# A change to a kernel

A Trainium2 kernel in raw Bass. Each change is traced through the code before it is run; then its result is given, and at the end why.

## The inputs

From the reference program:

~~~python
D_MODEL = 1024
BATCH = 1
SEQ = 256
DEPTH = 1
DEC_BATCH = 1
DEC_SEQ = 1024
PAST_LEN = 128
GRID_W = 64
NA_HEADS = 8
NA_HEAD_DIM = 64
NA_WIDTH = NA_HEADS * NA_HEAD_DIM
NA_KH_MAX = 8
NA_KW = 16
HG_HEADS = 4
HG_HEAD_DIM = 128
HG_WIDTH = HG_HEADS * HG_HEAD_DIM
HG_CHUNK = 64
N_EXPERTS = 16
EC_FACTOR = 2
D_FF = 2 * D_MODEL
IN_WIDTH = 3 * NA_WIDTH + 5 * HG_WIDTH + 2 * D_MODEL
ALPHA = (2 * DEPTH) ** 0.25
BETA = (8 * DEPTH) ** -0.25
LN_EPS = 1e-5
RMS_EPS = 1e-6
NEG_BIG = -1e30
F_MIN = 1e-30
kernel_name = 'hybrid_na_hgrn2_ec_encoder'
_drawn_inputs = setup_inputs
def setup_inputs(seed: int = 0) -> dict:
    key = jax.random.key(seed)
    ks = jax.random.split(key, 21)
    nrm = lambda k, shape, s: jax.random.normal(k, shape, jnp.float32) * s
    return {
        'x_prompt': nrm(ks[0], (BATCH, SEQ, D_MODEL), 1.0),
        'x_sample': nrm(ks[1], (DEC_BATCH, DEC_SEQ, D_MODEL), 1.0),
        'ln_in_g': 1.0 + nrm(ks[2], (D_MODEL,), 0.02),
        'ln_in_b': nrm(ks[3], (D_MODEL,), 0.02),
        'w_in': nrm(ks[4], (DEPTH, D_MODEL, IN_WIDTH), D_MODEL ** -0.5),
        'na_rpb': nrm(ks[5], (DEPTH, NA_HEADS, 2 * NA_KH_MAX - 1, 2 * NA_KW - 1), 0.1),
        'hg_lb_fwd': nrm(ks[6], (DEPTH, HG_WIDTH), 0.1),
        'hg_lb_bwd': nrm(ks[7], (DEPTH, HG_WIDTH), 0.1),
        'hg_norm_g': 1.0 + nrm(ks[8], (DEPTH, HG_WIDTH), 0.02),
        'w_branch_na': nrm(ks[9], (DEPTH, NA_WIDTH, D_MODEL), NA_WIDTH ** -0.5),
        'w_branch_hg': nrm(ks[10], (DEPTH, HG_WIDTH, D_MODEL), HG_WIDTH ** -0.5),
        'w_out': nrm(ks[11], (DEPTH, D_MODEL, D_MODEL), BETA * D_MODEL ** -0.5),
        'ln1_g': 1.0 + nrm(ks[12], (DEPTH, D_MODEL), 0.02),
        'ln1_b': nrm(ks[13], (DEPTH, D_MODEL), 0.02),
        'w_router': nrm(ks[14], (DEPTH, D_MODEL, N_EXPERTS), D_MODEL ** -0.5),
        'w_gate_e': nrm(ks[15], (DEPTH, N_EXPERTS, D_MODEL, D_FF), D_MODEL ** -0.5),
        'w_up_e': nrm(ks[16], (DEPTH, N_EXPERTS, D_MODEL, D_FF), D_MODEL ** -0.5),
        'w_down_e': nrm(ks[17], (DEPTH, N_EXPERTS, D_FF, D_MODEL), BETA * D_FF ** -0.5),
        'ln2_g': 1.0 + nrm(ks[18], (DEPTH, D_MODEL), 0.02),
        'ln2_b': nrm(ks[19], (DEPTH, D_MODEL), 0.02),
    }
def setup_inputs(seed=0):
    import zlib
    import numpy as np
    out = dict(_drawn_inputs(seed))
    spreads = {}
    factors = {'ln_in_b': 2.685,
     'na_rpb': 8.0,
     'hg_norm_g': 8.0,
     'ln1_g': 2.685,
     'ln2_g': 8.401,
     'ln2_b': 8.245,
     'ln1_b': 3.423}
    for name, (base, spread) in spreads.items():
        noise = np.random.default_rng([zlib.crc32(name.encode()), seed]).standard_normal(out[name].shape)
        drawn = base * np.exp(spread * noise) if base else spread * noise
        out[name] = __import__('jax').numpy.asarray(drawn.astype(out[name].dtype))
    for name, factor in factors.items():
        out[name] = (out[name] * factor).astype(out[name].dtype)
    return out
~~~

## The kernel

This version passes the check below. Parts that the changes do not touch are left out, as marked.

~~~python
import math
from contextlib import ExitStack
import concourse.bass as bass
from concourse import mybir
F32 = mybir.dt.float32
F32R = mybir.dt.float32r
I32 = mybir.dt.int32
U32 = mybir.dt.uint32
U8 = mybir.dt.uint8
ACT = mybir.ActivationFunctionType
ALU = mybir.AluOpType
AX = mybir.AxisListType
P = 128
D = 1024
KD = D // P
SEQS = ((0, 256), (256, 1024))
T = 1280
NT = T // P
GRID_W = 64
NA_HEADS, NA_DIM = 8, 64
KH, KW = 8, 16
HG_HEADS = 4
NAW = NA_HEADS * NA_DIM
HGW = HG_HEADS * P
IN_W = 3 * NAW + 5 * HGW + 2 * D
COL_Q, COL_K, COL_V = 0, NAW, 2 * NAW
COL_HQ, COL_ZF, COL_ZB, COL_I, COL_G = (3 * NAW + n * HGW for n in range(5))
COL_GATE = 3 * NAW + 5 * HGW
NE = 16
CAPS = (2 * 256 // NE, 2 * 1024 // NE)
TOK = CAPS[0] + CAPS[1]
FF = 2 * D
# ... lines 33 to 39 left out
class Steps:
    def __init__(self, per):
        self.per, self.base, self.n = per, 0, 0
    def round(self, r):
        assert self.n in (0, self.per), (self.n, self.per)
# ... lines 45 to 48 left out
class Stage:
# ... lines 50 to 53 left out
    def sb(self, name, shape, dt=F32):
        return self.ctx.enter_context(self.nc.sbuf_tensor(f"{self.name}_{name}", shape, dt))
    def ps(self, name, shape, dt=F32):
        return self.ctx.enter_context(self.nc.psum_tensor(f"{self.name}_{name}", shape, dt))
    def sem(self, name):
        self.semaphores.append(self.nc.alloc_semaphore(f"{self.name}_{name}"))
        return self.semaphores[-1]
    def sems(self, name, n):
        return [self.sem(f"{name}{i}") for i in range(n)]
    def release(self):
        if self.semaphores:
            self.nc.clear_and_free_semaphores(self.semaphores)
            self.nc.all_engine_barrier()
# ... lines 67 to 84 stand in the diff
    with ExitStack() as ctx:
        s = Stage(nc, ctx, "const")
        zeroed, made = s.sem("zeroed"), s.sem("made")
# ... lines 88 to 95 left out
def stage_norm_in(nc, ident, x, g, b, xln, xT_hi, xT_lo):
    with ExitStack() as ctx:
        s = Stage(nc, ctx, "ln0")
        x_in = s.sb("x_in", [P, 2, D])
        y = s.sb("y", [P, 2, D])
        g_all, b_all = s.sb("g_all", [P, D]), s.sb("b_all", [P, D])
        stats, mv = s.sb("stats", [P, 2, 6]), s.sb("mv", [P, 2])
        rstd, veps, minus_half = s.sb("rstd", [P, 1]), s.sb("veps", [P, 1]), s.sb("mhalf", [P, 1])
        tp = [s.ps(f"tp{u}", [P, D]) for u in range(2)]
        consts_in = s.sem("consts_in")
        x_ready, x_read = s.sems("x_ready", 2), s.sems("x_read", 2)
        half_made, var_eps = s.sem("half_made"), s.sem("var_eps")
        var_ready, rstd_ready = s.sem("var_ready"), s.sem("rstd_ready")
        chain, y_ready = s.sem("chain"), s.sems("y_ready", 2)
        y_stored, y_turned = s.sems("y_stored", 2), s.sems("y_turned", 2)
        hi_done, lo_done = s.sem("hi_done"), s.sems("lo_done", 2)
        with nc.Block() as block:
            @block.sync
            def _(sp):
                sp.dma_start(g_all[:], rows_of(g, D)).then_inc(consts_in, 16)
                sp.dma_start(b_all[:], rows_of(b, D)).then_inc(consts_in, 16)
                with sp.Fori(0, NT // 2) as i:
                    for u in range(2):
                        sp.wait_ge(x_read[u], i)
                        sp.dma_start(x_in[:, u, :], x[bass.ds((2 * i + u) * P, P), :]).then_inc(x_ready[u], 16)
            @block.vector
            def _(dve):
                dve.wait_ge(consts_in, 32)
                step = Steps(8)
                with dve.Fori(0, NT // 2) as i:
                    step.round(i)
                    for u in range(2):
# ... lines 128 to 140 left out
                        nc.vector.tensor_scalar(y[:, u, :], x_in[:, u, :], mv[:, 0:1], rstd[:], ALU.subtract,
                                                ALU.mult).then_inc(x_read[u], 1)
                        dve.wait_ge(x_read[u], i + 1)
                        nc.vector.tensor_tensor(y[:, u, :], y[:, u, :], g_all[:], ALU.mult).then_inc(chain, 1)
                        dve.wait_ge(chain, step.next())
                        nc.vector.tensor_tensor(y[:, u, :], y[:, u, :], b_all[:], ALU.add).then_inc(y_ready[u], 1)
# ... lines 147 to 157 left out
            def _(pool):
                nc.gpsimd.memset(minus_half[:], -0.5).then_inc(half_made, 1)
                pool.wait_ge(half_made, 1)
                with pool.Fori(0, NT // 2) as i:
                    for u in range(2):
                        t = 2 * i + u
                        count = held(pool, t + 1)
                        pool.wait_ge(half_made, 1)
                        pool.wait_ge(var_ready, count)
                        nc.gpsimd.tensor_scalar(veps[:], mv[:, 1:2], LN_EPS, None, ALU.add).then_inc(var_eps, 1)
# ... lines 168 to 170 left out
                        pool.wait_ge(half_made, 1)
                        pool.wait_ge(y_ready[u], count)
                        pool.dma_start(xln[bass.ds(t * P, P), :], y[:, u, :]).then_inc(y_stored[u], 16)
                for u in range(2):
                    pool.wait_ge(y_stored[u], 16 * (NT // 2))
# ... lines 176 to 196 left out
def stage_project(nc, w_in, h, xT_hi, xT_lo, bias_on_pool):
    NB = 5
    with ExitStack() as ctx:
# ... lines 200 to 206 left out
        copied, stored = s.sems("copied", NB), s.sems("stored", NB)
        w_view = w_in.rearrange("(k p) n -> p k n", p=P)
        with nc.Block() as block:
# ... lines 210 to 221 left out
            def _(act):
                def split(j, u, uses):
                    act.wait_ge(slab_done[u], uses)
                    for v in range(2):
                        act.wait_ge(w_ready[v], 16 * j + 16)
                        nc.scalar.activation(w_hi[:, u, 4 * v:4 * v + 4, :], raw[:, v], ACT.Copy)\
                          .then_inc(hi_done[v], 1)
# ... lines 229 to 250 left out
            def _(dve):
                def split(j, u):
                    for v in range(2):
                        dve.wait_ge(hi_done[v], j + 1)
                        nc.vector.tensor_tensor(w_lo[:, u, 4 * v:4 * v + 4, :], raw[:, v],
                                                w_hi[:, u, 4 * v:4 * v + 4, :].bitcast(F32), ALU.subtract)\
                          .then_inc(lo_done[v], 1)
# ... lines 258 to 296 left out
def attention_items():
    items = []
    for first, tokens in SEQS:
        rows = tokens // GRID_W
# ... lines 301 to 319 left out
def bias_tables(nc, padded, table, sems):
    loaded, masked = sems
    W = 2 * GRID_W - 1
    def on_pool(pool):
# ... lines 324 to 332 left out
        for half in range(2):
            rows = table[half * GRID_W:(half + 1) * GRID_W].rearrange("p h n c -> p (h n) c")
# ... lines 335 to 345 left out
def stage_attention(nc, ident, h, table, aT):
# ... lines 347 to 352 left out
    with ExitStack() as ctx:
# ... lines 354 to 364 left out
        loaded, stored, slot_done = s.sems("loaded", 2), s.sems("stored", 2), s.sems("slot_done", 2)
# ... lines 366 to 372 left out
        with nc.Block() as block:
# ... lines 374 to 393 left out
            def _(pe):
# ... lines 395 to 404 left out
                def turn(g, n):
# ... lines 406 to 446 left out
            def _(dve):
# ... lines 448 to 465 left out
                def norm(g, n):
# ... lines 467 to 530 left out
def stage_recurrence(nc, ident, h, lb_fwd, lb_bwd, o):
# ... lines 532 to 535 left out
    R = 2 + LEVELS
    NL = 1 + LEVELS
    with ExitStack() as ctx:
# ... lines 539 to 549 left out
        S = s.sb("S", [P, 2, NT, P])
# ... lines 551 to 597 left out
        with nc.Block() as block:
# ... lines 599 to 742 left out
            def _(dve):
                SETUP = 6 + 3 * LEVELS
                step = Steps(SETUP)
# ... lines 746 to 760 left out
                dve.wait_ge(chain, step.next())
                for n in range(LEVELS):
                    m = P >> (n + 1)
                    nc.vector.tensor_scalar(below[:], xor_i[:], 2.0 * m, None, ALU.is_lt).then_inc(chain, 1)
                    dve.wait_ge(chain, step.next())
                    nc.vector.scalar_tensor_tensor(mask[:, n, :], xor_i[:], float(m), below[:], ALU.is_ge, ALU.mult)\
                      .then_inc(chain, 1)
                    dve.wait_ge(chain, step.next())
# ... lines 769 to 777 left out
                with dve.Fori(0, HG_HEADS) as hd:
# ... lines 779 to 781 left out
                    for n, (a, count) in enumerate(CHUNK_GROUPS):
                        dve.wait_ge(sg_done, hd * NG + n + 1)
# ... lines 784 to 786 left out
                    for d in range(2):
                        dve.wait_ge(z_read, hd * 2 * NG + NG * (d + 1))
                        one_less, low = omlb[:, d, bass.ds(hd, 1)], lb[:, d, bass.ds(hd, 1)]
                        nc.vector.tensor_scalar(k[:, d], k[:, d], one_less, None, ALU.mult).then_inc(chain, 1)
                        count_of.next()
                        nc.vector.tensor_scalar(f[:, d], f[:, d], one_less, low, ALU.mult, ALU.add).then_inc(chain, 1)
# ... lines 793 to 804 left out
                    def differences(r):
                        if r >= 2:
                            wait_slot(dve, hd, r)
                            to, a, b = exponents(r)[3]
                            nc.vector.tensor_tensor(to, a, b, ALU.subtract).then_inc(dve_d, 1)
                    def weights(r):
# ... lines 811 to 813 left out
                        if r < 2:
                            nc.vector.tensor_tensor(y, y, k[:, r], ALU.mult).then_inc(w_ready, 1)
                            return
                        m = P >> (r - 1)
                        for side in range(2):
                            part = halves(chunked(y), m, side)
                            last = nc.vector.tensor_tensor(part, part, halves(chunked(k[:, side]), m, side), ALU.mult)
                        last.then_inc(w_ready, 1)
                    def gather(n):
                        for g, (a, count) in enumerate(CHUNK_GROUPS):
# ... lines 824 to 829 left out
                            else:
                                products = held(dve, (hd * NL + n) * NG + g + 1)
                                before = held(dve, (hd * NL + n - 1) * NG + g + 1)
# ... lines 833 to 837 left out
                    def states():
                        dve.wait_ge(dec_done, hd + 1)
                        steps = 0
                        for n, (d, a, count) in enumerate(ki_groups):
                            dve.wait_ge(ds_mm, hd * 2 * NG + n + 1)
                            order = list(range(a, a + count))
                            for c in order if d == 0 else reversed(order):
# ... lines 845 to 848 left out
                                add = sp_ps[n % 2][:, (c - a) * P:(c - a + 1) * P]
                                if c in (starts, ends)[d]:
                                    nc.vector.tensor_copy(S[:, d, to, :], add).then_inc(s_made, 1)
                                else:
                                    nc.vector.scalar_tensor_tensor(S[:, d, to, :], S[:, d, c, :], decay[:, d, c:c + 1],
                                                                   add, ALU.mult, ALU.add).then_inc(s_made, 1)
# ... lines 855 to 868 left out
def stage_mix(nc, ident, h, aT, o, norm_g, w_na, w_hg, mix):
    KB = NAW // P
    with ExitStack() as ctx:
        s = Stage(nc, ctx, "mix")
        wraw = s.sb("wraw", [P, KB, D])
        w_hi, w_lo = s.sb("w_hi", [P, 2, KB, D], F32R), s.sb("w_lo", [P, 2, KB, D], F32R)
        a_in, o_in, g_in = s.sb("a_in", [P, 2, KB, P]), s.sb("o_in", [P, 2, HGW]), s.sb("g_in", [P, 2, HGW])
# ... lines 876 to 894 stand in the diff
            def _(sp):
                for b, w in enumerate((w_na, w_hg)):
                    sp.wait_ge(w_lo_done, b)
                    sp.dma_start(wraw[:], w.rearrange("(k p) n -> p k n", p=P)).then_inc(w_in, 16)
                    if b == 0:
# ... lines 900 to 926 stand in the diff
                pool.wait_ge(norm_in, 16)
                pool.wait_ge(half_made, 1)
                def prepare(t, u, r):
                    pool.wait_ge(sg_done, t + 1)
                    nc.gpsimd.tensor_tensor(gg[:, u], g_in[:, u], sg[:, u], ALU.mult).then_inc(gg_half, 1)
                    pool.wait_ge(gg_half, t + 1)
                    nc.gpsimd.tensor_tensor(gg[:, u], gg[:, u], norm_all[:], ALU.mult).then_inc(gg_done, 1)
                    count = held(pool, t + 1)
                    pool.wait_ge(half_made, 1)
                    pool.wait_ge(ss_done, count)
                    nc.gpsimd.tensor_scalar(ss[:, u], ss[:, u], 1.0 / P, RMS_EPS, ALU.mult, ALU.add)\
                      .then_inc(var_done, 1)
                    pool.wait_ge(var_done, t + 1)
                    nc.gpsimd.tensor_tensor(rstd[:, u], ss[:, u], mhalf[:], ALU.pow).then_inc(rstd_done, 1)
                def add(t, u, r):
                    pool.wait_ge(stored[u], 16 * r)
                    for x in range(2):
                        if x == 0:
                            pool.wait_ge(prod_done, t + 1)
                        else:
                            pool.wait_ge(used[u], r + 1)
                        last = nc.gpsimd.tensor_tensor(out[:, u, x * 512:(x + 1) * 512], prod[:, u, x, 0],
                                                       prod[:, u, x, 1], ALU.add)
                    last.then_inc(out_done, 1)
                    count = held(pool, t + 1)
# ... lines 952 to 958 stand in the diff
            def _(dve):
                for b in range(2):
                    dve.wait_ge(w_hi_done, b + 1)
# ... lines 962 to 995 stand in the diff
                def turn(t, u, r):
                    pe.wait_ge(oh_done, t + 1)
                    for k in range(KB):
                        last = nc.tensor.transpose(tp[u][:, k * P:(k + 1) * P], oh[:, u, k * P:(k + 1) * P], ident[:])
# ... lines 1000 to 1006 stand in the diff
                            pe.wait_ge(prod_done, t)
                        else:
                            pe.wait_ge(used[1 - u], r + u)
                        for b in range(2):
                            for k in range(KB):
                                hi, lo = act_hi[:, u, b, k, :], act_lo[:, u, b, k, :]
                                nc.tensor.matmul(acc[x][b][:], hi, w_hi[:, b, k, cols], start=(k == 0), stop=False)
# ... lines 1014 to 1021 stand in the diff
        wraw = s.sb("wraw", [P, 4, D])
        w_hi, w_lo = s.sb("w_hi", [P, KD, D], F32R), s.sb("w_lo", [P, KD, D], F32R)
        wr = s.sb("wr", [P, KD, NE])
        g_all, b_all = s.sb("g_all", [P, D]), s.sb("b_all", [P, D])
        mix_in, x_in = s.sb("mix_in", [P, 2, D]), s.sb("x_in", [P, 2, D])
        m_hi, m_lo = s.sb("m_hi", [P, 2, KD, P], F32R), s.sb("m_lo", [P, 2, KD, P], F32R)
        x1_sb, y_sb = s.sb("x1_sb", [P, 2, D]), s.sb("y_sb", [P, 2, D])
# ... lines 1029 to 1033 left out
        tp, tx = s.ps("tp", [P, D]), s.ps("tx", [P, D])
        acc = [s.ps(f"acc{x}", [P, 512]) for x in range(2)]
        lg, at = s.ps("lg", [P, NE]), s.ps("at", [NE, P])
        w_in, w_hi_done, w_lo_done, small_in = (s.sem(n) for n in ("w_in", "w_hi_done", "w_lo_done", "small_in"))
        x_read = s.sems("x_read", 2)
        loaded, stored_x, stored_y = s.sems("loaded", 2), s.sems("stored_x", 2), s.sems("stored_y", 2)
        (m_turned, m_hi_done, m_lo_done, acc_done, summed, chain, var_ready, var_eps, rstd_ready, centred, x1_done,
         y_done, x1_turned, x1_copied, lg_done, maxed, exp_done, inverted, aff_done, aff_turned, aff_copied,
         half_made) = (s.sem(n) for n in (
             "m_turned", "m_hi_done", "m_lo_done", "acc_done", "summed", "chain", "var_ready", "var_eps",
             "rstd_ready", "centred", "x1_done", "y_done", "x1_turned", "x1_copied", "lg_done", "maxed", "exp_done",
             "inverted", "aff_done", "aff_turned", "aff_copied", "half_made"))
        w_view = w_out.rearrange("(k p) n -> p k n", p=P)
        with nc.Block() as block:
            @block.sync
            def _(sp):
                for v in range(2):
                    sp.wait_ge(w_lo_done, v)
                    sp.dma_start(wraw[:], w_view[:, 4 * v:4 * v + 4, :]).then_inc(w_in, 16)
                    if v == 0:
                        sp.dma_start(wr[:], w_router.rearrange("(k p) e -> p k e", p=P)).then_inc(small_in, 16)
                        sp.dma_start(g_all[:], rows_of(g, D)).then_inc(small_in, 16)
                        sp.dma_start(b_all[:], rows_of(b, D)).then_inc(small_in, 16)
                def load(t, u, r):
                    sp.wait_ge(x_read[u], r)
# ... lines 1059 to 1065 stand in the diff
                    act.wait_ge(w_in, 16 * v + 16)
                    nc.scalar.activation(w_hi[:, 4 * v:4 * v + 4], wraw[:], ACT.Copy).then_inc(w_hi_done, 1)
                def split(t, u, r):
                    act.wait_ge(m_turned, t + 1)
                    for x in range(2):
                        last = nc.scalar.activation(m_hi[:, u, 4 * x:4 * x + 4],
                                                    tp[:, x * 512:(x + 1) * 512].rearrange("p (k c) -> p k c", k=4),
                                                    ACT.Copy)
                    last.then_inc(m_hi_done, 1)
                def scale(t, u, r):
                    act.wait_ge(x1_done, t + 1)
                    act.wait_ge(stored_y[u], 16 * r)
                    nc.scalar.activation(y_sb[:, u], x1_sb[:, u], ACT.Copy, scale=ALPHA).then_inc(y_done, 1)
                def route(t, u, r):
                    act.wait_ge(x1_turned, t + 1)
                    for x in range(2):
                        last = nc.scalar.activation(x1T[:, 4 * x:4 * x + 4],
                                                    tx[:, x * 512:(x + 1) * 512].rearrange("p (k c) -> p k c", k=4),
                                                    ACT.Copy)
# ... lines 1085 to 1091 stand in the diff
                pool.wait_ge(half_made, 1)
                def norm(t, u, r):
                    count = held(pool, t + 1)
                    pool.wait_ge(half_made, 1)
                    pool.wait_ge(var_ready, count)
                    nc.gpsimd.tensor_scalar(veps[:], mv[:, 1:2], LN_EPS, None, ALU.add).then_inc(var_eps, 1)
                    pool.wait_ge(var_eps, t + 1)
                    nc.gpsimd.tensor_tensor(rstd[:], veps[:], mhalf[:], ALU.pow).then_inc(rstd_ready, 1)
                    rows = bass.ds(t * P, P)
                    pool.wait_ge(x1_done, t + 1)
                    pool.dma_start(x1[rows, :], x1_sb[:, u]).then_inc(stored_x[u], 16)
                    count = held(pool, t + 1)
# ... lines 1104 to 1110 stand in the diff
            @block.vector
            def _(dve):
                for v in range(2):
                    dve.wait_ge(w_hi_done, v + 1)
                    nc.vector.tensor_tensor(w_lo[:, 4 * v:4 * v + 4], wraw[:],
                                            w_hi[:, 4 * v:4 * v + 4].bitcast(F32), ALU.subtract)\
                      .then_inc(w_lo_done, 1)
                dve.wait_ge(small_in, 48)
                def split(t, u, r):
                    dve.wait_ge(m_hi_done, t + 1)
                    for x in range(2):
                        last = nc.vector.tensor_tensor(m_lo[:, u, 4 * x:4 * x + 4],
                                                       tp[:, x * 512:(x + 1) * 512].rearrange("p (k c) -> p k c", k=4),
                                                       m_hi[:, u, 4 * x:4 * x + 4].bitcast(F32), ALU.subtract)
                    last.then_inc(m_lo_done, 1)
                def norm(t, u, r):
                    for x in range(2):
                        cols = slice(x * 512, (x + 1) * 512)
                        dve.wait_ge(acc_done, 2 * t + x + 1)
                        nc.vector.scalar_tensor_tensor(x_in[:, u, cols], x_in[:, u, cols], ALPHA, acc[x][:],
                                                       ALU.mult, ALU.add).then_inc(summed, 1)
# ... lines 1132 to 1134 left out
                    count = held(dve, 3 * t + 2)
# ... lines 1136 to 1142 left out
                    nc.vector.tensor_scalar(x1_sb[:, u], x_in[:, u], mv[:, 0:1], rstd[:], ALU.subtract, ALU.mult)\
                      .then_inc(x_read[u], 1)
                    dve.wait_ge(x_read[u], r + 1)
                    nc.vector.tensor_tensor(x1_sb[:, u], x1_sb[:, u], g_all[:], ALU.mult).then_inc(chain, 1)
                    dve.wait_ge(chain, 3 * t + 3)
                    nc.vector.tensor_tensor(x1_sb[:, u], x1_sb[:, u], b_all[:], ALU.add).then_inc(x1_done, 1)
                def route(t, u, r):
                    dve.wait_ge(lg_done, t + 1)
                    nc.vector.tensor_reduce(nmax[:], lg[:], AX.X, ALU.max, negate=True).then_inc(maxed, 1)
                    dve.wait_ge(exp_done, t + 1)
                    nc.vector.reciprocal(inv[:], total[:]).then_inc(inverted, 1)
                    dve.wait_ge(inverted, t + 1)
# ... lines 1155 to 1161 stand in the diff
                def turn(t, u, r):
                    pe.wait_ge(loaded[u], 32 * r + 32)
                    pe.wait_ge(m_lo_done, t)
# ... lines 1165 to 1167 left out
                def product(t, u, r):
                    pe.wait_ge(m_lo_done, t + 1)
                    for x in range(2):
# ... lines 1171 to 1177 left out
                        last.then_inc(acc_done, 1)
                def route(t, u, r):
# ... lines 1180 to 1186 left out
                    for k in range(KD):
                        last = nc.tensor.matmul(lg[:], x1T[:, k, :], wr[:, k, :], start=(k == 0), stop=(k == KD - 1))
                    last.then_inc(lg_done, 1)
# ... lines 1190 to 1196 stand in the diff
        best, at, at_f = s.sb("best", [NE, TOK]), s.sb("at", [NE, TOK], U32), s.sb("at_f", [NE, TOK])
        tp = s.ps("tp", [P, 2, 2, NE])
        cleared, chain, found, turned, made = (s.sem(n) for n in ("cleared", "chain", "found", "turned", "made"))
        first_slot = (0, CAPS[0])
        with nc.Block() as block:
# ... lines 1202 to 1206 left out
            def _(dve):
                steps = 0
                for n, (start, count) in enumerate(SEQS):
# ... lines 1210 to 1225 left out
                for n, (start, _) in enumerate(SEQS):
                    cols = slice(first_slot[n], first_slot[n] + CAPS[n])
                    nc.vector.tensor_scalar(at_f[:, cols], at[:, cols], float(start), None, ALU.add).then_inc(found, 1)
                dve.wait_ge(turned, 1)
                dve.wait_ge(cleared, 2)
                for n in range(2):
                    nc.vector.tensor_copy(gates[n][:], tp[0:CAPS[n], n, 0, :]).then_inc(made, 1)
# ... lines 1233 to 1242 left out
def stage_experts(nc, ident, x1, w_gate, w_up, w_down, gates, picks, y):
# ... lines 1244 to 1246 left out
    CP, CS = CAPS
    with ExitStack() as ctx:
# ... lines 1249 to 1261 left out
        w_ready = s.sems("w_ready", RING)
        gate_mm, up_mm, down_mm = s.sems("gate_mm", 2), s.sems("up_mm", 2), s.sems("down_mm", SLICES)
        silu_done, hdn_made, down_copied = s.sems("silu_done", 2), s.sems("hdn_made", 2), s.sems("down_copied", 2)
        gathered, in_turned, in_read = s.sem("gathered"), s.sem("in_turned"), s.sem("in_read")
        out_turned, out_read, added = s.sem("out_turned"), s.sem("out_read"), s.sem("added")
        at_ready = s.sem("at_ready")
# ... lines 1268 to 1273 left out
        with nc.Block() as block:
# ... lines 1275 to 1289 left out
            def _(pool):
                def gather(e):
                    for n in range(2):
                        nc.gpsimd.tensor_copy(at_in[n][:], picks[n][:, bass.ds(e, 1)]).then_inc(at_ready, 1)
# ... lines 1294 to 1300 left out
                with pool.Fori(0, NE) as e:
                    pool.wait_ge(in_turned, 3 * e + 3)
                    pool.wait_ge(added, 32 * e)
                    for n in range(2):
                        nc.gpsimd.tensor_copy(at_out[n][:], picks[n][:, bass.ds(e, 1)]).then_inc(at_ready, 1)
# ... lines 1306 to 1311 left out
                    for n, src in enumerate((out_p, out_s)):
                        pool.indirect_dma_start(y, bass.IndirectOffsetOnAxis(at_out[n][:], 0), src[:], None,
                                                compute_op=ALU.add).then_inc(added, 16)
# ... lines 1315 to 1317 left out
            def _(pe):
# ... lines 1319 to 1333 left out
                def turn_out(e):
                    for j in range(4):
# ... lines 1336 to 1339 left out
                        part, b = (slice(0, CS), slice(CS, TOK))[j % 2], 1 - j % 2
# ... lines 1341 to 1394 left out
            def _(dve):
# ... lines 1396 to 1404 left out
                with dve.Fori(0, NE) as e:
                    for n in range(UNITS):
# ... lines 1407 to 1411 left out
                        nc.vector.tensor_tensor(hdn[:, 2 * n:2 * n + 2, :], sil[:, b], up_ps[b][:], ALU.mult)\
# ... lines 1413 to 1415 left out
                    for j in range(4):
# ... lines 1417 to 1419 left out
                        nc.vector.tensor_scalar(to[:, half], turn_ps[x][0:CAPS[x], :], gates[x][:, bass.ds(e, 1)], None,
                                                ALU.mult).then_inc(out_read, 1)
def stage_norm_out(nc, y, g, b, out):
    with ExitStack() as ctx:
        s = Stage(nc, ctx, "ln2")
        x_in, x_out = s.sb("x_in", [P, 2, D]), s.sb("x_out", [P, 2, D])
        g_all, b_all = s.sb("g_all", [P, D]), s.sb("b_all", [P, D])
        stats, mv, veps, rstd, mhalf = (s.sb(n, sh) for n, sh in (
            ("stats", [P, 2, 2, 6]), ("mv", [P, 2, 2]), ("veps", [P, 2]), ("rstd", [P, 2]), ("mhalf", [P, 1])))
        consts_in, half_made, var_eps, chain, var_ready = (s.sem(n) for n in (
            "consts_in", "half_made", "var_eps", "chain", "var_ready"))
        rstd_ready, x_ready, x_read, out_ready, stored = (s.sems(n, 2) for n in (
            "rstd_ready", "x_ready", "x_read", "out_ready", "stored"))
        with nc.Block() as block:
            @block.sync
            def _(sp):
                sp.dma_start(g_all[:], rows_of(g, D)).then_inc(consts_in, 16)
                sp.dma_start(b_all[:], rows_of(b, D)).then_inc(consts_in, 16)
# ... lines 1438 to 1444 stand in the diff
                    dve.wait_ge(x_ready[u], 16 * r + 16)
                    for x in range(2):
                        nc.vector.bn_stats(stats[:, u, x, :], x_in[:, u, x * 512:(x + 1) * 512]).then_inc(chain, 1)
                    count = held(dve, 2 * t + 2)
# ... lines 1449 to 1451 left out
                def shift(t, u, r):
                    dve.wait_ge(out_ready[u], 2 * r + 1)
                    nc.vector.tensor_tensor(x_out[:, u], x_out[:, u], b_all[:], ALU.add).then_inc(out_ready[u], 1)
                def centre(t, u, r):
                    dve.wait_ge(stored[u], 16 * r)
                    dve.wait_ge(var_ready, t + 1)
                    dve.wait_ge(rstd_ready[u], r + 1)
# ... lines 1459 to 1465 stand in the diff
                pool.wait_ge(half_made, 1)
                pool.wait_ge(consts_in, 32)
                def invert(t, u, r):
                    count = held(pool, t + 1)
                    pool.wait_ge(half_made, 1)
                    pool.wait_ge(var_ready, count)
                    nc.gpsimd.tensor_scalar(veps[:, u:u + 1], mv[:, u, 1:2], LN_EPS, None, ALU.add).then_inc(var_eps, 1)
                    pool.wait_ge(var_eps, t + 1)
                    nc.gpsimd.tensor_tensor(rstd[:, u:u + 1], veps[:, u:u + 1], mhalf[:], ALU.pow)\
                      .then_inc(rstd_ready[u], 1)
# ... lines 1476 to 1488 stand in the diff
          w_gate, w_up, w_down, ln2_g, ln2_b, out):
    def scratch(name, shape):
        return nc.dram_tensor(name, shape, F32).ap()
    xln, h, aT, o = scratch("xln", [T, D]), scratch("h", [T, IN_W]), scratch("aT", [NAW, T]), scratch("o", [T, HGW])
    mix, x1, y = scratch("mix", [T, D]), scratch("x1", [T, D]), scratch("y", [T, D])
    padded = nc.dram_tensor("padded", [NA_HEADS * (2 * KH - 1), GRID_W, 2 * GRID_W - 1], F32)
    with ExitStack() as ctx:
# ... lines 1496 to 1498 left out
        with ExitStack() as bias:
            b = Stage(nc, bias, "bias")
            table = b.sb("table", [P, NA_HEADS, NROW, GRID_W])
            with ExitStack() as front:
# ... lines 1503 to 1506 left out
                on_pool = [bias_pad(nc, rpb, padded.ap(), wide, f.sems("pad", 3)),
                           bias_tables(nc, padded, table, f.sems("table", 2))]
# ... lines 1509 to 1512 left out
        gates = [s.sb(f"gates{n}", [CAPS[n], NE]) for n in range(2)]
        picks = [s.sb(f"picks{n}", [CAPS[n], NE + 1], U32) for n in range(2)]
        with ExitStack() as routing:
            affT = Stage(nc, routing, "route").sb("affT", [NE, T])
            stage_out(nc, ident, mix, xln, w_out, ln1_g, ln1_b, w_router, x1, y, affT)
            stage_choose(nc, ident, affT, gates, picks)
        stage_experts(nc, ident, x1, w_gate, w_up, w_down, gates, picks, y)
# ... lines 1520 to 1542 left out
~~~

## The check

Each version is built for the chip and then run in the instruction-level simulator with its race detector on. The run must end, and the outputs must be finite and agree with the reference within bounds. A version can fail by a data race, a semaphore race, a deadlock, NaN or inf, wrong values, a read of memory that it has not written, or a refusal by the build. The simulator fills memory that was never written with NaN and refuses most reads of bytes that still belong to an earlier tile.

## Change 1, to the kernel above

~~~diff
--- before.py
+++ after.py
@@ -67,18 +67,19 @@
 def held(eng, count):
     return count if isinstance(count, int) else eng.to_reg(count)
 def in_steps(eng, parts):
-    def step(i, u, whole):
-        for n, part in enumerate(parts):
-            if whole or 0 <= 2 * i + u - n < NT:
-                part(2 * i + u - n, (u - n) % 2, i + (u - n) // 2)
-    assert len(parts) <= 3 and NT % 2 == 0
-    for u in range(2):
-        step(0, u, False)
-    with eng.Fori(1, NT // 2) as i:
+    last = max(lag for lag, _ in parts)
+    def step(i, u):
+        for lag, part in parts:
+            if not isinstance(i, int) or 0 <= 2 * i + u - lag < NT:
+                part(2 * i + u - lag, (u - lag) % 2, i + (u - lag) // 2)
+    first = (last + 1) // 2
+    for n in range(2 * first):
+        step(n // 2, n % 2)
+    with eng.Fori(first, NT // 2) as i:
         for u in range(2):
-            step(i, u, True)
-    for u in range(2):
-        step(NT // 2, u, False)
+            step(i, u)
+    for n in range(NT, NT + last):
+        step(n // 2, n % 2)
 def rows_of(vector_ap, n):
     return bass.AP(vector_ap.tensor, offset=vector_ap.offset, ap=[[0, P], [1, n]])
 def stage_consts(nc, ident):
@@ -876,19 +877,20 @@
         gates = s.sb("gates", [P, 2, 2, D])
         norm_all = s.sb("norm_all", [P, HGW])
         act_hi, act_lo = (s.sb(n, [P, 2, 2, KB, P], F32R) for n in ("act_hi", "act_lo"))
-        sg, gg, sq, oh = (s.sb(n, [P, 2, HGW]) for n in ("sg", "gg", "sq", "oh"))
+        sg, gg, sq, on, oh = (s.sb(n, [P, 2, HGW]) for n in ("sg", "gg", "sq", "on", "oh"))
         ss, rstd, mhalf = s.sb("ss", [P, 2, HG_HEADS]), s.sb("rstd", [P, 2, HG_HEADS]), s.sb("mhalf", [P, HG_HEADS])
         prod = s.sb("prod", [P, 2, 2, 2, 512])
         out = s.sb("out", [P, 2, D])
         tp = [s.ps(f"tp{u}", [P, 512]) for u in range(2)]
         acc = [[s.ps(f"acc{x}{b}", [P, 512]) for b in range(2)] for x in range(2)]
         w_in, w_hi_done, w_lo_done, norm_in = (s.sem(n) for n in ("w_in", "w_hi_done", "w_lo_done", "norm_in"))
-        loaded, stored = s.sems("loaded", 2), s.sems("stored", 2)
-        used, gates_done = s.sems("used", 2), s.sem("gates_done")
-        (sg_done, a_hi, a_lo, gg_half, gg_done, half_made, chain, ss_done, var_done, rstd_done, oh_done,
-         oh_turned, o_hi, o_lo, acc_done, prod_done) = (s.sem(n) for n in (
-             "sg_done", "a_hi", "a_lo", "gg_half", "gg_done", "half_made", "chain", "ss_done",
-             "var_done", "rstd_done", "oh_done", "oh_turned", "o_hi", "o_lo", "acc_done", "prod_done"))
+        loaded, gates_in, stored = s.sems("loaded", 2), s.sems("gates_in", 2), s.sems("stored", 2)
+        multiplied = s.sems("multiplied", 2)
+        formed, used, gates_done = s.sems("formed", 2), s.sems("used", 2), s.sem("gates_done")
+        (sg_done, a_hi, a_lo, gg_half, gg_done, half_made, squared, scaled, ss_done, var_done, rstd_done, oh_done,
+         oh_turned, o_hi, acc_done, prod_done) = (s.sem(n) for n in (
+             "sg_done", "a_hi", "a_lo", "gg_half", "gg_done", "half_made", "squared", "scaled", "ss_done",
+             "var_done", "rstd_done", "oh_done", "oh_turned", "o_hi", "acc_done", "prod_done"))
         out_done = s.sem("out_done")
         with nc.Block() as block:
             @block.sync
@@ -900,27 +902,34 @@
                         sp.dma_start(norm_all[:], rows_of(norm_g, HGW)).then_inc(norm_in, 16)
                 def load(t, u, r):
                     rows = bass.ds(t * P, P)
-                    sp.wait_ge(used[u], r)
+                    sp.wait_ge(formed[u], r)
                     sp.dma_start(a_in[:, u], aT[:, rows].rearrange("(k p) t -> p k t", p=P)).then_inc(loaded[u], 16)
                     sp.dma_start(o_in[:, u], o[rows, :]).then_inc(loaded[u], 16)
                     sp.dma_start(g_in[:, u], h[rows, COL_G:COL_G + HGW]).then_inc(loaded[u], 16)
-                    sp.dma_start(gates[:, u].rearrange("p b n -> p (b n)"), h[rows, COL_GATE:COL_GATE + 2 * D])\
-                      .then_inc(loaded[u], 16)
-                in_steps(sp, [load])
+                def load_gates(t, u, r):
+                    sp.wait_ge(used[u], r)
+                    sp.dma_start(gates[:, u].rearrange("p b n -> p (b n)"),
+                                 h[bass.ds(t * P, P), COL_GATE:COL_GATE + 2 * D]).then_inc(gates_in[u], 16)
+                in_steps(sp, [(0, load), (1, load_gates)])
             @block.scalar
             def _(act):
                 for b in range(2):
                     act.wait_ge(w_in, 16 * b + 16)
                     nc.scalar.activation(w_hi[:, b], wraw[:], ACT.Copy).then_inc(w_hi_done, 1)
                 def prepare(t, u, r):
-                    act.wait_ge(loaded[u], 64 * r + 64)
+                    act.wait_ge(loaded[u], 48 * r + 48)
+                    act.wait_ge(formed[u], r)
                     nc.scalar.activation(sg[:, u], g_in[:, u], ACT.Sigmoid).then_inc(sg_done, 1)
+                def form(t, u, r):
+                    act.wait_ge(multiplied[u], r)
                     nc.scalar.activation(act_hi[:, u, 0], a_in[:, u], ACT.Copy).then_inc(a_hi, 1)
-                    nc.scalar.activation(gates[:, u], gates[:, u], ACT.Sigmoid).then_inc(gates_done, 1)
                     act.wait_ge(oh_turned, t + 1)
                     nc.scalar.activation(act_hi[:, u, 1], tp[u][:].rearrange("p (k c) -> p k c", k=KB), ACT.Copy)\
                       .then_inc(o_hi, 1)
-                in_steps(act, [prepare])
+                def open_gates(t, u, r):
+                    act.wait_ge(gates_in[u], 16 * r + 16)
+                    nc.scalar.activation(gates[:, u], gates[:, u], ACT.Sigmoid).then_inc(gates_done, 1)
+                in_steps(act, [(0, prepare), (1, form), (2, open_gates)])
             @block.gpsimd
             def _(pool):
                 nc.gpsimd.memset(mhalf[:], -0.5).then_inc(half_made, 1)
@@ -952,7 +961,7 @@
                     pool.wait_ge(half_made, 1)
                     pool.wait_ge(out_done, count)
                     pool.dma_start(mix[bass.ds(t * P, P), :], out[:, u]).then_inc(stored[u], 16)
-                in_steps(pool, [prepare, add])
+                in_steps(pool, [(0, prepare), (3, add)])
                 for u in range(2):
                     pool.wait_ge(stored[u], 16 * (NT // 2))
             @block.vector
@@ -962,34 +971,40 @@
                     nc.vector.tensor_tensor(w_lo[:, b], wraw[:], w_hi[:, b].bitcast(F32), ALU.subtract)\
                       .then_inc(w_lo_done, 1)
                 def prepare(t, u, r):
-                    dve.wait_ge(loaded[u], 64 * r + 64)
-                    nc.vector.tensor_tensor(sq[:, u], o_in[:, u], o_in[:, u], ALU.mult).then_inc(chain, 1)
-                    dve.wait_ge(chain, 2 * t + 1)
+                    dve.wait_ge(loaded[u], 48 * r + 48)
+                    nc.vector.tensor_tensor(sq[:, u], o_in[:, u], o_in[:, u], ALU.mult).then_inc(squared, 1)
+                    dve.wait_ge(squared, t + 1)
                     nc.vector.tensor_reduce(ss[:, u], sq[:, u].rearrange("p (h c) -> p h c", c=P), AX.X, ALU.add)\
                       .then_inc(ss_done, 1)
+                def form(t, u, r):
                     dve.wait_ge(a_hi, t + 1)
                     nc.vector.tensor_tensor(act_lo[:, u, 0], a_in[:, u], act_hi[:, u, 0].bitcast(F32), ALU.subtract)\
                       .then_inc(a_lo, 1)
                     dve.wait_ge(rstd_done, t + 1)
-                    nc.vector.tensor_tensor(sq[:, u].rearrange("p (h c) -> p h c", c=P),
+                    nc.vector.tensor_tensor(on[:, u].rearrange("p (h c) -> p h c", c=P),
                                             o_in[:, u].rearrange("p (h c) -> p h c", c=P),
                                             rstd[:, u].unsqueeze(2).to_broadcast([P, HG_HEADS, P]), ALU.mult)\
-                      .then_inc(chain, 1)
-                    dve.wait_ge(chain, 2 * t + 2)
+                      .then_inc(scaled, 1)
+                    dve.wait_ge(scaled, t + 1)
                     dve.wait_ge(gg_done, t + 1)
-                    nc.vector.tensor_tensor(oh[:, u], sq[:, u], gg[:, u], ALU.mult).then_inc(oh_done, 1)
+                    nc.vector.tensor_tensor(oh[:, u], on[:, u], gg[:, u], ALU.mult).then_inc(oh_done, 1)
+                def split(t, u, r):
                     dve.wait_ge(o_hi, t + 1)
                     nc.vector.tensor_tensor(act_lo[:, u, 1], tp[u][:].rearrange("p (k c) -> p k c", k=KB),
-                                            act_hi[:, u, 1].bitcast(F32), ALU.subtract).then_inc(o_lo, 1)
+                                            act_hi[:, u, 1].bitcast(F32), ALU.subtract)\
+                      .then_inc(formed[u], 1)
                 def weigh(t, u, r):
                     dve.wait_ge(gates_done, t + 1)
                     for x in range(2):
-                        dve.wait_ge(acc_done, 2 * t + x + 1)
+                        if x == 0:
+                            dve.wait_ge(acc_done, t + 1)
+                        else:
+                            dve.wait_ge(multiplied[u], r + 1)
                         for b in range(2):
                             last = nc.vector.tensor_tensor(prod[:, u, x, b], acc[x][b][:],
                                                            gates[:, u, b, x * 512:(x + 1) * 512], ALU.mult)
                         last.then_inc(prod_done if x == 0 else used[u], 1)
-                in_steps(dve, [prepare, weigh])
+                in_steps(dve, [(0, prepare), (1, form), (3, weigh), (1, split)])
             @block.tensor
             def _(pe):
                 pe.wait_ge(w_lo_done, 2)
@@ -1000,7 +1015,7 @@
                     last.then_inc(oh_turned, 1)
                 def product(t, u, r):
                     pe.wait_ge(a_lo, t + 1)
-                    pe.wait_ge(o_lo, t + 1)
+                    pe.wait_ge(formed[u], r + 1)
                     for x in range(2):
                         cols = slice(x * 512, (x + 1) * 512)
                         if x == 0:
@@ -1014,8 +1029,8 @@
                                 nc.tensor.matmul(acc[x][b][:], hi, w_lo[:, b, k, cols], start=False, stop=False)
                                 last = nc.tensor.matmul(acc[x][b][:], lo, w_hi[:, b, k, cols], start=False,
                                                         stop=(k == KB - 1))
-                        last.then_inc(acc_done, 1)
-                in_steps(pe, [turn, product])
+                        last.then_inc(acc_done if x == 0 else multiplied[u], 1)
+                in_steps(pe, [(1, turn), (2, product)])
 def stage_out(nc, ident, mix, xln, w_out, g, b, w_router, x1, y, affT):
     with ExitStack() as ctx:
         s = Stage(nc, ctx, "out")
@@ -1059,7 +1074,7 @@
                     rows = bass.ds(t * P, P)
                     sp.dma_start(mix_in[:, u], mix[rows, :]).then_inc(loaded[u], 16)
                     sp.dma_start(x_in[:, u], xln[rows, :]).then_inc(loaded[u], 16)
-                in_steps(sp, [load])
+                in_steps(sp, [(0, load)])
             @block.scalar
             def _(act):
                 for v in range(2):
@@ -1085,7 +1100,7 @@
                     last.then_inc(x1_copied, 1)
                     act.wait_ge(maxed, t + 1)
                     nc.scalar.activation(aff[:], lg[:], ACT.Exp, bias=nmax[:], accum_out=total[:]).then_inc(exp_done, 1)
-                in_steps(act, [split, scale, route])
+                in_steps(act, [(0, split), (1, scale), (2, route)])
             @block.gpsimd
             def _(pool):
                 nc.gpsimd.memset(mhalf[:], -0.5).then_inc(half_made, 1)
@@ -1104,7 +1119,7 @@
                     pool.wait_ge(half_made, 1)
                     pool.wait_ge(y_done, count)
                     pool.dma_start(y[rows, :], y_sb[:, u]).then_inc(stored_y[u], 16)
-                in_steps(pool, [norm])
+                in_steps(pool, [(0, norm)])
                 for u in range(2):
                     pool.wait_ge(stored_x[u], 16 * (NT // 2))
                     pool.wait_ge(stored_y[u], 16 * (NT // 2))
@@ -1155,7 +1170,7 @@
                     nc.vector.tensor_scalar(aff[:], aff[:], inv[:], None, ALU.mult).then_inc(aff_done, 1)
                     dve.wait_ge(aff_turned, t + 1)
                     nc.vector.tensor_copy(affT[:, bass.ds(t * P, P)], at[:]).then_inc(aff_copied, 1)
-                in_steps(dve, [split, norm, route])
+                in_steps(dve, [(0, split), (1, norm), (2, route)])
             @block.tensor
             def _(pe):
                 pe.wait_ge(w_lo_done, 2)
@@ -1190,7 +1205,7 @@
                     pe.wait_ge(aff_done, t + 1)
                     pe.wait_ge(aff_copied, t)
                     nc.tensor.transpose(at[:], aff[:], ident[:]).then_inc(aff_turned, 1)
-                in_steps(pe, [turn, product, route])
+                in_steps(pe, [(0, turn), (1, product), (2, route)])
 def stage_choose(nc, ident, affT, gates, picks):
     with ExitStack() as ctx:
         s = Stage(nc, ctx, "choose")
@@ -1438,7 +1453,7 @@
                 def load(t, u, r):
                     sp.wait_ge(x_read[u], r)
                     sp.dma_start(x_in[:, u], y[bass.ds(t * P, P), :]).then_inc(x_ready[u], 16)
-                in_steps(sp, [load])
+                in_steps(sp, [(0, load)])
             @block.vector
             def _(dve):
                 def measure(t, u, r):
@@ -1459,7 +1474,7 @@
                     nc.vector.tensor_scalar(x_out[:, u], x_in[:, u], mv[:, u, 0:1], rstd[:, u:u + 1], ALU.subtract,
                                             ALU.mult).then_inc(x_read[u], 1)
                 dve.wait_ge(consts_in, 32)
-                in_steps(dve, [measure, centre, shift])
+                in_steps(dve, [(0, measure), (1, centre), (2, shift)])
             @block.gpsimd
             def _(pool):
                 nc.gpsimd.memset(mhalf[:], -0.5).then_inc(half_made, 1)
@@ -1476,13 +1491,13 @@
                 def scale(t, u, r):
                     pool.wait_ge(x_read[u], r + 1)
                     nc.gpsimd.tensor_tensor(x_out[:, u], x_out[:, u], g_all[:], ALU.mult).then_inc(out_ready[u], 1)
-                in_steps(pool, [invert, scale])
+                in_steps(pool, [(0, invert), (1, scale)])
             @block.scalar
             def _(act):
                 def store(t, u, r):
                     act.wait_ge(out_ready[u], 2 * r + 2)
                     act.dma_start(out[bass.ds(t * P, P), :], x_out[:, u]).then_inc(stored[u], 16)
-                in_steps(act, [store])
+                in_steps(act, [(0, store)])
                 for u in range(2):
                     act.wait_ge(stored[u], 16 * (NT // 2))
 def build(nc, x, ln_in_g, ln_in_b, w_in, rpb, lb_fwd, lb_bwd, norm_g, w_na, w_hg, w_out, ln1_g, ln1_b, w_router,
~~~

### Trace

1. Hunks in order.
- `in_steps`: parts become `(lag, part)`; prologue, loop and epilogue lengths follow the largest lag.
- mix allocations: new `on`; semaphores `gates_in`, `multiplied`, `formed`, `squared`, `scaled` replace `chain` and `o_lo`.
- mix SP: gates move to `load_gates`, lag 1; `load` waits on `formed`.
- mix ACT: `prepare`, `form`, `open_gates` at lags 0, 1, 2.
- mix Pool: `add` goes from lag 1 to lag 3.
- mix DVE: `prepare` 0, `form` 1, `weigh` 3, `split` 1; `acc_done` counts only x = 0.
- mix PE: `turn` 1, `product` 2; x = 1 increments `multiplied[u]`.
- stage_out and ln2: the same parts with explicit lags.

2. Does the helper cover every tile once? With NT = 10 and last = 3, `first = (last + 1) // 2` is 2. The prologue runs n = 0..3, the loop i = 2..4 gives n = 4..9, and the epilogue gives n = 10, 11, 12. At n = 3, lag 3 gives t = 0, u = (1-3)%2 = 0, r = 1-1 = 0. At n = 4 it gives t = 1, u = 1, r = 0. At n = 12 it gives t = 9, u = 1, r = 4. For last = 2, first = 1 and the epilogue is 10, 11; the loop starts with t = 0, which is legal. For last = 1 the epilogue is 10; for last = 0 it is empty. The indexing closes, including in stage_out and ln2.

3. Are the load slots reused safely? `load(t)` waits `formed[u] >= r`, which counts `split(t-2)`. That split waited `o_hi`, so ACT had read `a_in` and `g_in`. Earlier on DVE, `form` waited `rstd_done` and `gg_done`, so Pool had read `g_in`, and DVE had issued its reads of `a_in` and `o_in` before it. The Trainium skill gives the ScalarE, VectorE and GpSimdE queues as strict FIFO. `loaded[u]` receives three increments of 16, matching `48 * r + 48`. The next round starts only after both waiters have passed. `gates_in[u]` receives 16 per round, and `load_gates` waits for `used[u] >= r`, the last reader of `gates`.

4. Are the split operands safe? ACT `form(t)` waits `multiplied[u] >= r`, so product(t-2) has read `act_hi` and `act_lo`. DVE writes `act_lo[:, u, 0]` after `a_hi`, and `act_lo[:, u, 1]` after `o_hi`, both behind that wait. PE product waits `a_lo` t+1 and `formed[u]` r+1, so all four operands exist. `on` is written and completed under `scaled` before `oh` reads it. `sg` is rewritten after `formed[u] >= r`; `gg`, `ss`, `rstd` and `oh` inherit that order through `sg_done`, `ss_done` and the loads. These close.

5. PSUM: `tp0`, `tp1` and four `acc` tensors take one 2 KiB bank each, six of eight. turn(t) rewrites `tp[u]` after product(t-2) has waited for split(t-2), and that split follows ACT's read. product(t) writes `acc[0]` after `prod_done >= t`, and `acc[1]` after `used[1 - u] >= r + u`: t = 4 asks for `used[1] >= 2`, increments from weigh(1) and weigh(3); t = 5 asks for `used[0] >= 3`, ending with weigh(4). `acc_done` at t+1 agrees with one increment per tile, and `multiplied[u]` at r+1 agrees too. No bank conflict appears.

6. Can the new order lock? At DVE step n, weigh(n-3) needs product(n-3), PE step n-1. That needs split(n-3), already run at DVE step n-2. Gates for n-3 are loaded at SP step n-2 and opened at ACT step n-1; the turn(n-2) that ACT needs depends on form(n-2), DVE step n-1. SP's load(n) precedes its wait for weigh(n-3), so DVE can reach that weigh. Pool issues prepare(n) before add(n-3). Each dependency points backwards; no cycle.

7. Space: `on` adds 4 KiB per partition. The stage comes to about 170 KiB against about 208 KiB usable. All new vector operands are SBUF, or one PSUM input with one SBUF input, and the new writes stay in SBUF.

8. What protects `prod[:, u]`, written by `weigh(t)` and read by Pool's `add(t-2)`? `weigh` waits on `gates_done`, `acc_done` and `multiplied[u]` only; none is a Pool semaphore. The indirect order is DVE's `dve.wait_ge(rstd_done, t + 1)` in `form`. At step n, form(n-1) observes Pool's prepare(n-1). Before that prepare, Pool finished step n-2, which includes add(n-5), because add itself waits for `out_done`. weigh(n-3) overwrites exactly the slot of tile n-5. Middle trip n = 7: form(6) waits for prepare(6), which follows add(2); weigh(4) overwrites tile 2's slot. That is covered with no tile to spare. n = 10: form(9) waits for `rstd_done >= 10`, after add(5); weigh(7) overwrites tile 5's slot. Covered.

9. The tail differs. At n = 11 DVE runs only weigh(8), since `form` and `split` have run out of tiles. It writes `prod[:, 0]`, last read by add(6). Pool's step 9 is prepare(9) and then add(6), so the last Pool fact DVE holds, `rstd_done` = 10, precedes add(6). Could another route carry it? `gates_done >= 9` comes from SP's `used[0] >= 4`, which is DVE's own weigh(6). `acc_done >= 9` comes from product(8), whose waits are `a_lo`, `formed[0]`, `prod_done` and `used[1]`. `multiplied[0] >= 5` comes from the same product. Only the store on Pool's queue and the final `stored` waits follow add(6). Nothing reaches DVE.

10. At n = 12 the same holds for weigh(9), writing `prod[:, 1]` against add(7), from Pool step 10. In the old schedule weigh(9) at step 10 overwrote tile 7's slot, while `rstd_done` = 10 already implied add(7). The old tail was therefore ordered; the lag of 3 removed that cover. The skill says engines run in parallel and synchronise only through semaphores, so Pool's reads and DVE's writes have no order here.

11. Ranking: indexing, counts, PSUM and progress close. The unordered pair is Pool's add(6) reading `prod[:, 0]` and DVE's weigh(8) writing it, repeated for tiles 7 and 9. Values may well survive because Pool usually gets there early, but the missing order is present on every schedule. The forecast is a data race on SBUF.

Verdict before the run: it fails with a data race (chance of passing: 7 in 100).

### Result

The version failed with a data race.

~~~text
RaceCondition: Single-core race (core 0)
WRITE(mix_prod) without proper synchronization with prior op READ(mix_prod) which is Pool instruction #224, but this WRITE is only synchronized with Pool instructions through #223.
Prior Instruction I-4652 :  PL TensorTensor wait:S[mix_prod_done]>=R[Pool_tmp_4649] out=[dt.float32@mix_out_set:[[2048, 128], [1, 512]]] in=[dt.float32@mix_prod_set:[[4096, 128], [1, 512]], dt.float32@mix_prod_set+512:[[4096, 128], [1, 512]]] op=AluOpType.add 
Current Instruction I-4829 : DVE TensorTensor wait:S[mix_acc_done]>=9 out=[dt.float32@mix_prod_set:[[4096, 128], [1, 512]]] in=[dt.float32@mix_acc00_set:[[512, 128], [1, 512]], dt.float32@mix_gates_set:[[4096, 128], [1, 512]]] op=AluOpType.mult 
~~~

## Trying a fix

Step 9 found this. The write, DVE I-4829 with `mix_acc_done` >= 9, is weigh(8); the read, Pool I-4652, #224, is the x = 0 half of add(6); DVE is ordered only through #223. `weigh` needs its own wait on Pool, which also covers weigh(9).

~~~diff
--- before.py
+++ after.py
@@ -995,4 +995,5 @@
                       .then_inc(formed[u], 1)
                 def weigh(t, u, r):
+                    dve.wait_ge(stored[u], 16 * r)
                     dve.wait_ge(gates_done, t + 1)
                     for x in range(2):
~~~

A store of slot `u` follows the `out_done` wait of its add, so `16 * r` orders add(t-2) before weigh(t); for weigh(8) and weigh(9) the count is 64. The next increment of `stored[u]` follows weigh(t) through `prod_done`, so no semaphore race appears. At DVE step n the awaited store belongs to Pool step n-2, so no cycle forms. The wait is stricter than `out_done`. A second hidden fault in the tail remains the main risk. Chance of passing: 90 in 100.

The patched version passed the check.

The pass confirms that `dve.wait_ge(stored[u], 16 * r)` supplies the missing order under the check; the patched version was not run on a chip. It cures the fault and asks for more than needed: `weigh(t)` waits for the whole store of `add(t-2)`, where the end of its reads would do. The overlap of that store with `weigh(t)` is given up; change 1's lags stay.

## Why change 1 failed

The rule is the Trainium skill's: engines run in parallel and synchronise only through semaphores. Before change 1, `weigh` had no Pool wait either, but its lag of 1 protected it: `weigh(9)` ran after DVE had waited for `prepare(9)`, which follows `add(7)` on Pool. A chip has no order here in the failing version either, so a late Pool could add overwritten products; this was not run on a chip.

The trace in hindsight. The verdict was right. Step 9 decided it: it placed `add(6)` after the last Pool fact that DVE holds, and followed the other waits of `weigh(8)` back without reaching Pool's read. Step 8 gave the right reason for the covered loop, and step 10 the right reason for the old tail.

One sentence of step 9 is too narrow: besides the store and the final `stored` waits, Pool's later adds also follow `add(6)`, but `weigh(8)` does not wait for them either. The remark in step 11 that Pool usually gets there early is a guess. The patched version keeps the same lags and space, which supports the progress and space findings under the check.

To carry over. When a software pipeline's lags change, look for a wait, direct or through other waits, that follows the last reader of each reused slot on another engine. Check the loop and also the epilogue, where a stage whose wait carried the order may already have stopped.
